# A change to a kernel

A Trainium2 kernel in raw Bass for eight cores. Each change is traced through the code before it is run; then its result is given, and at the end why.

## The inputs

From the reference program:

~~~python
D_MODEL = 1024
BATCH = 1
SEQ = 512
DEPTH = 1
DEC_BATCH = 8
DEC_SEQ = 1
PAST_LEN = 512
PAGE_SIZE = 128
HEAD_DIM = 64
HEADS_PER_GROUP = 4
DIL_GROUPS = ((128, 1), (512, 4), (2048, 16))
N_ATT_GROUPS = len(DIL_GROUPS)
ATT_WIDTH = N_ATT_GROUPS * HEADS_PER_GROUP * HEAD_DIM
ATT_OUT = HEADS_PER_GROUP * HEAD_DIM
QBLOCK = 128
POOL_WINDOWS = (2, 4, 8, 16)
N_POOL_GROUPS = len(POOL_WINDOWS)
POOL_WIDTH = D_MODEL // 2
POOL_GROUP = POOL_WIDTH // N_POOL_GROUPS
POOL_BUF = max(POOL_WINDOWS) - 1
SSM_WIDTH = D_MODEL // 2
SSM_GROUP_CH = 16
SSM_GROUPS = SSM_WIDTH // SSM_GROUP_CH
SSM_STATE = 64
N_BRANCH = 3
IN_COLS = 3 * ATT_WIDTH + POOL_WIDTH + SSM_WIDTH + N_BRANCH * D_MODEL
SPLIT_POINTS = (ATT_WIDTH, 2 * ATT_WIDTH, 3 * ATT_WIDTH,
                3 * ATT_WIDTH + POOL_WIDTH, 3 * ATT_WIDTH + POOL_WIDTH + SSM_WIDTH)
D_FF = ((8 * D_MODEL + 3 * 256 - 1) // (3 * 256)) * 256
ALPHA = (2 * DEPTH) ** 0.25
BETA = (8 * DEPTH) ** -0.25
LN_EPS = 1e-5
~~~

The reference program's inputs, by name, type and shape, before any split over the cores:

~~~text
x_prompt: float32 [1, 512, 1024]
x_sample: float32 [8, 1, 1024]
cache_k_w128: float32 [1, 8, 128, 4, 64]
cache_v_w128: float32 [1, 8, 128, 4, 64]
cache_k_w512: float32 [1, 8, 512, 4, 64]
cache_v_w512: float32 [1, 8, 512, 4, 64]
cache_k_w2048: float32 [1, 8, 512, 4, 64]
cache_v_w2048: float32 [1, 8, 512, 4, 64]
state_pool: float32 [1, 8, 15, 512]
state_ssm_re: float32 [1, 8, 32, 64]
state_ssm_im: float32 [1, 8, 32, 64]
w_in: float32 [1, 1024, 6400]
pool_w: float32 [1, 4, 128, 128]
pool_scale: float32 [1, 512]
ssm_lambda_re: float32 [1, 32, 64]
ssm_lambda_im: float32 [1, 32, 64]
ssm_b_re: float32 [1, 32, 64, 16]
ssm_b_im: float32 [1, 32, 64, 16]
ssm_c_re: float32 [1, 32, 16, 64]
ssm_c_im: float32 [1, 32, 16, 64]
ssm_d: float32 [1, 512]
ssm_log_step: float32 [1, 32]
ssm_w_glu: float32 [1, 512, 512]
w_br_att: float32 [1, 256, 1024]
w_br_pool: float32 [1, 512, 1024]
w_br_ssm: float32 [1, 512, 1024]
w_out: float32 [1, 1024, 1024]
ln1_g: float32 [1, 1024]
ln1_b: float32 [1, 1024]
ffn_w_gate: float32 [1, 1024, 2816]
ffn_w_up: float32 [1, 1024, 2816]
ffn_w_down: float32 [1, 2816, 1024]
ln2_g: float32 [1, 1024]
ln2_b: float32 [1, 1024]
~~~

## The kernel

This version passes the check below. Parts that the changes do not touch are left out, as marked.

~~~python
import math
from contextlib import ExitStack
import numpy as np
import concourse.bass as bass
from concourse import mybir
F32 = mybir.dt.float32
I32 = mybir.dt.int32
ALU = mybir.AluOpType
ACT = mybir.ActivationFunctionType
AX = mybir.AxisListType
P = 128
CORES = 8
D = 1024
SEQ, DEC = 512, 8
KD = D // P
FF = 2816
KF = FF // P
# ... lines 18 to 22 left out
PBUF = 15
MIX = 512
ATT = N_GROUPS * HEADS * E
COL_K, COL_V, COL_POOL, COL_SSM, COL_GATE = ATT, 2 * ATT, 3 * ATT, 3 * ATT + MIX, 3 * ATT + 2 * MIX
CH = 8
OWN = SEQ // CH
T = OWN + 1
# ... lines 30 to 39 left out
HALF_COLS, QUART = D // 2, D // 4
WIDE = HALF_COLS + QUART
PAIRS = 16
DKEYS = (P, P, PAST // DILATION[2])
DK = sum(DKEYS)
DCOLS = DK + N_GROUPS
# ... lines 46 to 70 stand in the diff
INDEX = {name: n for n, (name, _, _) in enumerate(GROUPS)}
BLOCKS_OF = {name: k * len(panels) for name, k, panels in GROUPS}
FIRST = {}
for _name, _, _ in GROUPS:
    FIRST[_name] = sum(BLOCKS_OF[n] for n in FIRST)
N_BLOCKS = sum(BLOCKS_OF.values())
# ... lines 77 to 86 stand in the diff
    if _name in ROWS:
        assert FIRST[_name] % CHUNK == 0 and BLOCKS_OF[_name] % CHUNK == 0
        for _c in range(FIRST[_name] // CHUNK, (FIRST[_name] + BLOCKS_OF[_name]) // CHUNK):
            TILED_CHUNK[_c] = len(TILED_CHUNK) + 1
# ... lines 91 to 97 stand in the diff
VEC = {}
for _name, _n in (("ln1_g", 8), ("ln1_b", 8), ("ln2_g", 8), ("ln2_b", 8), ("pool_scale", 4), ("ssm_d", 4), ("lam_re", 16),
                  ("lam_im", 16), ("log_step", 16), ("h0_re", 16), ("h0_im", 16), ("rfix", 8)):
# ... lines 101 to 113 stand in the diff
    for i in range(N_CHUNKS):
        if i in starts:
            free = list(range(n, n + starts[i])) + free
            n += starts[i]
        slots.append(free.pop(0))
        free.append(slots[-1])
    return slots
def build(nc, io):
    ctx = ExitStack()
    with ctx:
        place = [((nc.sbuf_base + 31) // 32) * 32]
        def region(size):
            where = place[0]
            place[0] += (size + 31) // 32 * 32
            return where
        def at(name, shape, dt=F32, offset=None):
            where = region(4 * int(np.prod(shape[1:]))) if offset is None else offset
            return nc.alloc_sbuf_tensor_at(name, shape, dt, offset=where)
        class Area:
            def __init__(self, size):
                self.start, self.next, self.end = region(size), 0, size
            def at(self, name, shape, dt=F32):
                t = at(name, shape, dt, self.start + self.next)
                self.next += (4 * int(np.prod(shape[1:])) + 31) // 32 * 32
                assert self.next <= self.end, (name, self.next)
                return t
        class Over:
            def __init__(self, start, end):
                self.next, self.end = start, end
            def at(self, name, shape):
                t = at(name, shape, F32, self.next)
                self.next += (4 * int(np.prod(shape[1:])) + 31) // 32 * 32
                assert self.next <= self.end, (name, self.next)
                return t
        ring_slots = [at(f"ring{n}", [P, CHUNK * P]) for n in range(RING0)]
# ... lines 149 to 155 stand in the diff
        std_t = at("std_t", [P, 2])
        rstd = at("rstd", [P, 2])
        eye2 = at("eye2", [P, P])
# ... lines 159 to 162 left out
        yp = at("yp", [P, 4, T])
        gel = at("gel", [P, 4, T])
        gtmp = at("gtmp", [P, 4, T])
        ys = at("ys", [P, 4, T])
        ya = at("ya", [P, 2, T])
# ... lines 168 to 179 left out
        early = Area(46 * 1024)
# ... lines 181 to 191 left out
        bt = early.at("bt", [P, 2, 4, P])
# ... lines 193 to 202 left out
        spool = at("spool", [PBUF, MIX])
        sel = at("sel", [PBUF, 4, T])
        ident = at("ident", [P, P])
        q_t = at("q_t", [P, 6, T])
        att = Area(41 * 1024)
# ... lines 208 to 213 left out
        pt = att.at("pt", [P, 2, 6 * P])
        kc = att.at("kc", [P, 2, DCOLS])
        cv = att.at("cv", [P, 3, 2 * P])
        qbd = att.at("qbd", [P, N_GROUPS, 2, HEADS])
# ... lines 218 to 231 stand in the diff
        def sem(name):
# ... lines 233 to 249 stand in the diff
            engine.wait_ge(drained[slot_of(name)], INDEX[name] // 2 + 1)
        def bank(name, n=0):
            return ps[:, 2 * slot_of(name) + n, :]
        def narrow(name, panels, width=T, first=0):
            return bank(name)[:, first:first + panels * width].rearrange("p (o t) -> p o t", o=panels)
        def both_banks(name, width=WIDE):
            return ps[:, 2 * slot_of(name):2 * slot_of(name) + 2, :].rearrange("p b c -> p (b c)")[:, 0:width]
        slots = chunk_slots()
        users = {}
# ... lines 259 to 269 stand in the diff
            def weights(i):
                turn = users[slots[i]].index(i)
                if turn:
                    before = users[slots[i]][turn - 1]
# ... lines 274 to 282 stand in the diff
                    sp.wait_ge(sem("h_done"), 4)
                    for t, src in ((g2, "g2"), (b2, "b2")):
                        sp.dma_start(t[:, :], io[src]).then_inc(sem("gb_in"), 16)
                sp.dma_start(ring_slots[slots[i]][:, :], io["stream"][i]).then_inc(sem(f"chunk_in{slots[i]}"), 16)
            def stack(ct):
                wait_drained(sp, f"U{ct}")
                sp.dma_start(io["scratch"][ct], u_ssm[:, ct, :]).then_inc(sem(f"u_out{ct}"), 16)
            def unstack(ct):
                sp.wait_ge(sem(f"u_out{ct}"), 16)
                sp.wait_ge(sem("stack_zeros"), 1)
# ... lines 293 to 298 left out
            half = CHUNK * P // 2
            sp.dma_start(ring_slots[0][:, 0:half], io["stream"][0][:, 0:half]).then_inc(sem("first_in"), 16)
            sp.dma_start(x[:, 0:2, :], io["x"][:, 0:2, :]).then_inc(sem("x_in0"), 16)
            for n in range(1, 4):
                sp.dma_start(x[:, 2 * n:2 * n + 2, :], io["x"][:, 2 * n:2 * n + 2, :]).then_inc(sem(f"x_in{n}"), 16)
            sp.dma_start(ring_slots[0][:, half:], io["stream"][0][:, half:]).then_inc(sem("chunk_in0"), 16)
# ... lines 305 to 317 left out
            for n in range(3):
                sp.wait_ge(sem("y_done"), n + 1)
                if n == 0:
                    sp.dma_start(io["out_yd"], yout[QUAD - 1::QUAD, HALF_COLS:]).then_inc(sem("y_sent"), 16)
                else:
                    part = slice(QUART * (n - 1), QUART * n)
                    sp.dma_start(io["out_y"][:, part], yout[:, part]).then_inc(sem("y_sent"), 16)
            sp.wait_ge(sem("y_sent"), 48)
        @block.gpsimd
        def _(pool):
            count = [0]
            tt = nc.gpsimd.tensor_tensor
            def link(ins):
                count[0] += 1
                ins.then_inc(sem("pool_seq"), 1)
                pool.wait_ge(sem("pool_seq"), count[0])
# ... lines 334 to 338 left out
            ins.then_inc(sem("stack_zeros"), 1)
            for n in range(4):
                pool.wait_ge(sem(f"x_in{n}"), 16)
# ... lines 342 to 349 stand in the diff
            for h in range(HEADS):
                r = slice(64 * (h % 2), 64 * (h % 2) + 64)
                ins = nc.gpsimd.tensor_copy(qbd[r, :, h // 2, h:h + 1],
# ... lines 353 to 361 left out
            wait_drained(pool, "POOL")
# ... lines 363 to 369 left out
        def _(pe):
            mm = nc.tensor.matmul
            def tr(out, in_):
                n = in_.partition_size()
                return nc.tensor.transpose(out, in_, ident[0:n, 0:n])
            def moves(name, j, k):
                if name[0] == "U" or name[:2] in ("K0", "V0"):
                    return [(x[:, k, 0:SPLIT], bank(name)[:, 0:SPLIT]), (x[:, k, SPLIT:COLS], bank(name, 1)[:, 0:COLS - SPLIT])]
                if name in ("K1", "V1"):
                    return [(x[:, k, PARTNER0:COLS], bank(name)[:, W1 * j:W1 * j + W1])]
# ... lines 380 to 451 stand in the diff
                        q = 2 * (k // 4) + g
                        mm(bank(name)[QUAD * q:QUAD * q + QUAD, P * (k % 4):P * (k % 4) + P], src[:, k, QUAD * g:QUAD * g + QUAD], eye2[:, :],
                           start=k % 4 == 0, stop=False, skip_group_check=True)
                for k in range(KD):
# ... lines 456 to 471 stand in the diff
                    ins = tr(ps[:, 5, P * b:P * b + P], xh[:, HALF_COLS + P * b:HALF_COLS + P * b + P])
                ins.then_inc(sem("x_turned"), 1)
                pe.wait_ge(sem("xh_done"), 2)
                for b, c in ((0, 4), (1, 6)):
                    tr(ps[:, c, 0:P], xh[:, P * b:P * b + P]).then_inc(sem("x_turned"), 1)
                wait_drained(pe, "OUT")
# ... lines 478 to 491 stand in the diff
                for kind, groups in ((0, 2), (1, TILES)):
                    ins = mm(ps[:, 5, 256 + 32 * kind:256 + 32 * kind + 6 * groups], same[:, kind, :],
                             rstat[:, kind, 0:groups, :].rearrange("p j s -> p (j s)"), start=True, stop=True)
                ins.then_inc(sem("stat_spread"), 1)
# ... lines 496 to 504 left out
            def state_in(ct):
# ... lines 506 to 509 left out
                for q in range(4):
                    for n in range(2):
                        c = 2 * T * (q % 2) + T * n
                        for g in range(2):
                            r = slice(E * g, E * g + E)
                            ins = mm(ps[r, 4 + q // 2, c:c + T], bt[:, n, q, r], ust[ct][:, 2 * q + g, :], start=True, stop=True)
# ... lines 516 to 523 stand in the diff
                    for hc in range(2):
                        src = v0[:, hc, P * kt:P * kt + P] if kt < 4 else (v1[:, hc, 0:P] if kt == 4 else v2[:, hc, 0:OWN])
                        n = OWN if kt == 5 else P
# ... lines 527 to 529 left out
            def scores(hc):
                if hc == 0:
                    pe.wait_ge(sem("vtok_copied"), 1)
                    wait_drained(pe, "KV2")
                    wait_drained(pe, "Q")
# ... lines 535 to 542 left out
            def turn(hc):
# ... lines 544 to 600 left out
            def pool_map():
                pe.wait_ge(sem("pt_copied"), 2)
                wait_drained(pe, "POOL")
# ... lines 604 to 607 left out
            def keep_warm(n):
                pe.wait_ge(sem("ones_set"), 1)
                for _ in range(n):
                    mm(ps[:, 6, 0:4 * T], ones[:, :], x_own[:, 0, 0:4, :].rearrange("p g t -> p (g t)"), start=True, stop=True)
            def warm_up():
                pe.wait_ge(sem("ones_set"), 1)
                for _ in range(IDLE["start"]):
# ... lines 615 to 637 stand in the diff
                    todo[s[0]](*s[1:])
            stats(1)
        @block.scalar
        def _(act):
            A = nc.scalar.activation
            def load(dst, src, name):
                act.dma_start(dst, src).then_inc(sem(name), 16)
# ... lines 645 to 649 left out
            A(par[:, 7, :], par[:, 5, :], ACT.Sin).then_inc(sem("sin_done"), 1)
            load(bb[:, :, :, :], io["b"], "b_in")
            load(ident[:, :], io["ident"], "ident_in")
            def loads(n):
# ... lines 654 to 668 left out
            def drain(name):
                wait_group(act, name)
                done = drained[slot_of(name)]
                if name[0] == "U" or name[:2] in ("K0", "V0"):
                    dst, n = {"U": u_ssm, "K": k0, "V": v0}[name[0]], int(name[-1])
# ... lines 674 to 677 left out
                    ins.then_inc(done, 1)
                elif name in ("K1", "V1"):
                    A((k1 if name == "K1" else v1)[:, :, :], narrow(name, 2, W1), ACT.Copy).then_inc(done, 1)
                elif name == "KV2":
                    A(k2[:, :, :], narrow(name, 2), ACT.Copy)
                    A(v2[:, :, :], narrow(name, 2, T, 2 * T), ACT.Copy).then_inc(done, 1)
                elif name == "Q":
                    A(q_t[:, :, :], narrow(name, 6), ACT.Copy).then_inc(done, 1)
                elif name == "POOL":
                    both = ps[:, 2 * slot_of(name):2 * slot_of(name) + 2, 0:4 * T].rearrange("p b (g w) -> p b g w", g=2)
# ... lines 688 to 694 stand in the diff
                act.wait_ge(sem("bt_turned"), ct + 1)
                if ct:
                    for g in range(2):
                        act.wait_ge(sem(f"v_formed{g}"), ct)
                A(bt[:, :, :, :].rearrange("p n q s -> p n (q s)"), ps[:, 6:8, :], ACT.Copy).then_inc(sem("bt_copied"), 1)
            def v_copy(ct):
# ... lines 701 to 704 left out
                A(vsb[:, :, :].rearrange("p (b q) c -> p b (q c)", b=2), ps[:, 4:6, 0:4 * T], ACT.Copy).then_inc(sem("v_copied"), 1)
            def vtok_copy():
# ... lines 707 to 709 left out
                A(v_tok[0:OWN, 5, :], ps[0:OWN, 6, 2 * P:4 * P], ACT.Copy).then_inc(sem("vtok_copied"), 1)
            def exp(hc):
# ... lines 712 to 714 left out
            def turned(hc):
# ... lines 716 to 718 left out
                A(pt[0:OWN, hc, 5 * P:6 * P], ps[0:OWN, 5, P:2 * P], ACT.Copy).then_inc(sem("pt_copied"), 1)
            def decode_exp():
# ... lines 721 to 723 left out
            def decode_turned():
# ... lines 725 to 728 left out
                A(cv[32:32 + N_GROUPS, 2, :], ps[32:32 + N_GROUPS, 7, P:3 * P], ACT.Copy).then_inc(sem("dp_copied"), 1)
            def ya_copy():
                act.wait_ge(sem("pv_formed"), 2)
                A(ya[:, :, :], ps[:, 4, 0:2 * T].rearrange("p (o t) -> p o t", o=2), ACT.Copy).then_inc(sem("ya_done"), 1)
            def gelu():
                act.wait_ge(sem("gel_in"), 1)
                A(gtmp[:, :, :], gtmp[:, :, :], ACT.Tanh, scale=math.sqrt(2 / math.pi)).then_inc(sem("gel_tanh"), 1)
            def std(n):
# ... lines 737 to 746 stand in the diff
                    for h in range(2):
                        k = 4 * h + b
# ... lines 749 to 790 stand in the diff
            V = nc.vector
            count = [0]
            told = {}
            def link(ins):
                count[0] += 1
                ins.then_inc(sem("dve_seq"), 1)
                dve.wait_ge(sem("dve_seq"), count[0])
            def tell(ins, name):
                told[name] = told.get(name, 0) + 1
                ins.then_inc(sem(name), 1)
                dve.wait_ge(sem(name), told[name])
# ... lines 802 to 818 left out
            def unit_square():
                both = par[:, PR:PR + 2, :]
# ... lines 821 to 828 left out
            def params():
# ... lines 830 to 833 left out
                def exp(out, a):
# ... lines 835 to 917 left out
            def scan(ct):
# ... lines 919 to 924 left out
                both = vsb[:, :, :].rearrange("p q (n c) -> p n q c", n=2)
# ... lines 926 to 934 left out
            def scores(hc):
# ... lines 936 to 953 left out
            def gelu():
                dve.wait_ge(sem("y_formed"), TILES)
# ... lines 956 to 964 left out
                tell(V.scalar_tensor_tensor(gel[:, :, :], gtmp[:, :, :], 1.0, gel[:, :, :], ALU.add, ALU.mult), "gel_done")
            def pool_scale():
                dve.wait_ge(sem("pm_formed"), 1)
                s = vec[:, VEC["pool_scale"]].unsqueeze(2).broadcast_to([P, 4, T])
                V.tensor_tensor(yp[:, :, :], ps[:, 5, 0:4 * T].rearrange("p (o t) -> p o t", o=4), s, ALU.mult).then_inc(sem("yp_done"), 1)
            def glu():
# ... lines 971 to 1009 stand in the diff
                V.bn_stats(stat[:, 0, :], bank(name)[:, 0:HALF_COLS])
                link(V.bn_stats(stat[:, 1, :], bank(name, 1)[:, 0:QUART]))
                tell(V.tensor_tensor(rstat[:, :, :, :], stat[:, :, :].unsqueeze(2).broadcast_to([P, 2, TILES, 6]),
                                     mask[:, :, :].unsqueeze(3).broadcast_to([P, 2, TILES, 6]), ALU.mult), "stat_done")
# ... lines 1014 to 1019 left out
            def norm_first():
                moments(0, "OUT")
                inverse(0)
                for i, part in enumerate(PARTS):
                    kind = 1 if i == 0 else 0
                    ins = V.tensor_scalar(xh[:, part], both_banks("OUT")[:, part], mv[:, kind, 0:1], rstd[:, kind:kind + 1],
                                          ALU.subtract, ALU.mult)
                    if i < 2:
                        ins.then_inc(sem("xh_done"), 1)
                    else:
                        ins.then_inc(drained[slot_of("OUT")], 1)
                view, dst = decode_column("x_turned", ps[:, 5, 0:2 * P], x1_t)
                g, b = (vec[:, VEC[f"ln1_{c}"]].rearrange("p (q b) -> p q b", q=TILES) for c in "gb")
                link(V.tensor_tensor(dst, view, g, ALU.mult))
                tell(V.tensor_tensor(dst, dst, b, ALU.add), "x1_dve")
                for b, c in ((1, 6), (3, 5)):
                    dve.wait_ge(sem("x_turned"), b + 2)
                    for h in range(2):
                        k = 4 * h + b
                        g, s = (vec[:, VEC[f"ln1_{v}"]][:, k:k + 1] for v in "gb")
                        ins = V.tensor_scalar(x1_t[:, k, 0:OWN], ps[:, c, OWN * h:OWN * h + OWN], g, s, ALU.mult, ALU.add)
                    ins.then_inc(sem("x1_dve"), 1)
            def swiglu(i):
# ... lines 1043 to 1055 stand in the diff
                for i, part in enumerate(PARTS):
                    kind = 1 if i == 0 else 0
                    V.scalar_tensor_tensor(yout[:, part], both_banks("DN")[:, part], mv[:, kind, 0:1], g2[:, part], ALU.subtract, ALU.mult
# ... lines 1059 to 1065 left out
            def averages():
                def step(s):
# ... lines 1068 to 1088 left out
                ins.then_inc(sem("xbar_done"), 1)
# ... lines 1090 to 1102 left out
            scores(0)
            scores(1)
            normalise(0)
            normalise(1)
# ... lines 1107 to 1117 stand in the diff
            norm_last()
def core_constants(core):
    j = np.arange(OWN)
    key_j, key_s = np.empty(SEQ, np.int64), np.empty(SEQ, np.int64)
# ... lines 1122 to 1129 left out
        at = 0
# ... lines 1131 to 1141 left out
    sel = np.zeros((PBUF, 4, T), np.float32)
# ... lines 1143 to 1165 left out
def core_inputs(core, a):
    xs = np.zeros((SEQ, D), np.float32)
    first = CH - 1 - core
# ... lines 1169 to 1198 left out
    return {n: np.ascontiguousarray(v, dtype=np.float32) for n, v in out.items()}
def weight_stream(a):
    blocks = []
# ... lines 1202 to 1208 stand in the diff
    s = np.concatenate(blocks).reshape(N_CHUNKS, CHUNK, P, P)
    return np.ascontiguousarray(s.transpose(0, 2, 1, 3).reshape(N_CHUNKS, P, CHUNK * P))
def kernel(**inputs):
# ... lines 1212 to 1219 left out
        return np.stack([r.results[c][name] for c in range(CORES)])
# ... lines 1221 to 1224 left out
    ys = joined("out_yd")
# ... lines 1226 to 1240 left out
~~~

## The check

Each version is built for the chip and then run in the instruction-level simulator with its race detector on. The run must end, and the outputs must be finite and agree with the reference within bounds. A version can fail by a data race, a semaphore race, a deadlock, NaN or inf, wrong values, a read of memory that it has not written, or a refusal by the build. The simulator fills memory that was never written with NaN and refuses most reads of bytes that still belong to an earlier tile.

## Change 1, to the kernel above

~~~diff
--- before.py
+++ after.py
@@ -46,25 +46,25 @@
 TILES = 4
 QUAD = P // TILES
 KORDER = (0, 4, 1, 5, 2, 6, 3, 7)
-FFW = 512
-N_FF = -(-FF // FFW)
+N_FF = KF // 2
 def group_table():
     win = "w_in"
     out = [(f"U{c}", KD, [(win, COL_SSM + P * c)]) for c in range(4)]
-    out += [(f"K0{h}", KD, [(win, COL_K + P * h)]) for h in range(2)]
-    out += [(f"V0{h}", KD, [(win, COL_V + P * h)]) for h in range(2)]
-    out += [("K1", KD, [(win, COL_K + 256 + P * h) for h in range(2)]),
-            ("V1", KD, [(win, COL_V + 256 + P * h) for h in range(2)]),
-            ("KV2", KD, [(win, c + 512 + P * h) for c in (COL_K, COL_V) for h in range(2)]),
-            ("Q", KD, [(win, P * n) for n in range(6)]),
-            ("POOL", KD, [(win, COL_POOL + P * g) for g in range(4)])]
-    for b, name in ((0, "GA"), (1, "GP"), (2, "GS")):
-        out += [(name, KD, [(win, COL_GATE + D * b + P * o) for o in range(8)])]
-    for name, w, k in (("BP", "w_br_pool", 4), ("GLU", "ssm_w_glu", 4), ("BA", "w_br_att", 2), ("BS", "w_br_ssm", 4), ("OUT", "w_out", KD)):
-        out += [(name, k, [(w, P * o) for o in range(4 if name == "GLU" else 8)])]
-    for i in range(N_FF - 1):
-        out += [(f"FF{i}", KD, [(w, FFW * i + P * q) for q in range(4) for w in ("ffn_w_gate", "ffn_w_up")])]
-    out += [(f"FF{N_FF - 1}", KD, [(w, FFW * (N_FF - 1) + P * h) for h in range(2) for w in ("ffn_w_gate", "ffn_w_up")])]
+    one = {f"{n}0{h}": (KD, [(win, c + P * h)]) for n, c in (("K", COL_K), ("V", COL_V)) for h in range(2)}
+    one["K1"] = (KD, [(win, COL_K + 256 + P * h) for h in range(2)])
+    one["V1"] = (KD, [(win, COL_V + 256 + P * h) for h in range(2)])
+    one["KV2"] = (KD, [(win, c + 512 + P * h) for c in (COL_K, COL_V) for h in range(2)])
+    one["Q"] = (KD, [(win, P * n) for n in range(6)])
+    one["POOL"] = (KD, [(win, COL_POOL + P * g) for g in range(4)])
+    for b, name in enumerate(("GA", "GP", "GS")):
+        for h in range(2):
+            one[f"{name}{h}"] = (KD, [(win, COL_GATE + D * b + 512 * h + P * o) for o in range(4)])
+    out += [(name, *one[name]) for name in ("K00", "Q", "K01", "K1", "V1", "V00", "KV2", "V01", "POOL", "GA0", "GA1", "GP0", "GP1", "GS0", "GS1")]
+    for name, w, k in (("BP0", "w_br_pool", 4), ("BP1", "w_br_pool", 4), ("BA0", "w_br_att", 2), ("GLU", "ssm_w_glu", 4),
+                       ("BA1", "w_br_att", 2), ("BS0", "w_br_ssm", 4), ("BS1", "w_br_ssm", 4)):
+        out += [(name, k, [(w, (512 if name[-1] == "1" else 0) + P * o) for o in range(4)])]
+    out += [("OUT", KD, [("w_out", P * o) for o in range(8)])]
+    out += [(f"FF{i}", KD, [(w, P * (2 * i + o)) for w in ("ffn_w_gate", "ffn_w_up") for o in range(2)]) for i in range(N_FF)]
     out += [("DN", KF, [("ffn_w_down", P * o) for o in range(8)])]
     return out
 GROUPS = group_table()
@@ -77,10 +77,7 @@
 CHUNK = 16
 N_CHUNKS = N_BLOCKS // CHUNK
 assert N_BLOCKS % CHUNK == 0
-ROWS = {name: (k, len(panels)) for name, k, panels in GROUPS
-        if name in ("GA", "GP", "GS", "BP", "BS", "BA", "OUT", "DN") or name[:2] == "FF"}
-def k_order(name):
-    return KORDER if name == "OUT" or name[:2] == "FF" else tuple(range(ROWS[name][0]))
+ROWS = {name: (k, len(panels)) for name, k, panels in GROUPS if name in ("OUT", "DN")}
 PANELS, PANEL_OF_CHUNK, TILED_CHUNK, LAST_TILED = {}, {}, {}, {}
 for _name, _k, _panels in GROUPS:
     _before = max(PANELS.values(), default=0)
@@ -91,7 +88,7 @@
             LAST_TILED[_name] = TILED_CHUNK[_c]
         PANELS[_name] = _before
     else:
-        PANELS[_name] = _before + max(len(_panels), 1)
+        PANELS[_name] = _before + len(_panels)
         for _j in range(len(_panels)):
             for _b in range(_k):
                 PANEL_OF_CHUNK[(FIRST[_name] + _j * _k + _b) // CHUNK] = _before + _j + 1
@@ -101,13 +98,12 @@
     _at = sum(s.stop - s.start for s in VEC.values())
     VEC[_name] = slice(_at, _at + _n)
 N_VEC = sum(s.stop - s.start for s in VEC.values())
-IDLE = {"start": 6, "m": 4, "x1": 4}
-AFTER = {"K01": [("bt", 0)], "V00": [("v", 0)], "V01": [("bt", 1)], "K1": [("v", 1)], "V1": [("bt", 2)], "KV2": [("v", 2)],
-         "Q": [("bt", 3)], "POOL": [("v", 3), ("vtok",)]}
-INSIDE = {("GA", 2): [("scores", 0)], ("GA", 6): [("scores", 1)], ("GP", 1): [("turn", 0)], ("GP", 4): [("turn", 1), ("dscores",)],
-          ("GS", 0): [("dturn",)], ("GS", 1): [("y",)], ("GS", 3): [("pm",)], ("GS", 4): [("pv",)]}
+IDLE = {"start": 6, "x1": 4}
+AFTER = {"K00": [("bt", 0)], "Q": [("v", 0), ("bt", 1)], "K01": [("v", 1)], "K1": [("bt", 2)], "V1": [("v", 2)], "V00": [("bt", 3)],
+         "KV2": [("v", 3)], "V01": [("vtok",)], "POOL": [("scores", 0)], "GA0": [("scores", 1)], "GA1": [("turn", 0)],
+         "GP0": [("turn", 1), ("dscores",)], "GP1": [("y",)], "GS0": [("dturn",)], "GS1": [("pm",), ("pv",)]}
 RING0 = 7
-AREAS = {"u": (9, 1), "x": (13, 2), "early": (25, 5)}
+AREAS = {"u": (9, 1), "x": (18, 2), "early": (27, 5)}
 def chunk_slots():
     free, slots, n = list(range(RING0)), [], RING0
     starts = {first: count for first, count in AREAS.values()}
@@ -149,7 +145,7 @@
         vec = at("vec", [P, N_VEC])
         ones = at("ones", [P, P])
         small = at("small", [P, 32])
-        tg = at("tg", [P, 3, WIDE])
+        tg = at("tg", [P, 24, T])
         stat = at("stat", [P, 2, 6])
         rstat = at("rstat", [P, 2, TILES, 6])
         mv = at("mv", [P, 2, 2])
@@ -218,14 +214,14 @@
         vd = att.at("vd", [P, 2, N_GROUPS])
         ptd = att.at("ptd", [P, 3, HEADS])
         late = Over(att.start, att.start + att.end)
-        z, wide, m = (late.at(n, [P, WIDE]) for n in ("z", "wide", "m"))
-        m_t = late.at("m_t", [P, KD, T])
+        z = late.at("z", [P, KD, T])
+        m = late.at("m", [P, KD, T])
+        wide = late.at("wide", [P, 4, T])
         xh = late.at("xh", [P, WIDE])
         x1_t = late.at("x1_t", [P, KD, T])
         f_t = late.at("f_t", [P, KF, T])
+        ft, fa = (late.at(n, [P, 2, 2 * T]) for n in ("ft", "fa"))
         yout = late.at("yout", [P, WIDE])
-        again = Over(att.start, att.start + 3 * 4 * WIDE)
-        ft, fa, fo = (again.at(n, [P, 2, 3 * P]) for n in ("ft", "fa", "fo"))
         assert place[0] <= nc.sbuf_usable_end, place[0]
         ps = ctx.enter_context(nc.psum_tensor("ps", [P, 8, 512], F32))
         sems = {}
@@ -233,17 +229,20 @@
             if name not in sems:
                 sems[name] = ctx.enter_context(nc.semaphore(name))
             return sems[name]
-        panel_done = sem("panel_done")
+        panel_done = [sem("panel_done0"), sem("panel_done1")]
         drained = [sem("drained0"), sem("drained1")]
         tile_done = [sem(f"tile_done{q}") for q in range(TILES)]
         def wait_tiles(engine, n):
             for q in range(TILES):
                 engine.wait_ge(tile_done[q], n)
+        def wait_panels(engine, n):
+            for g in range(2):
+                engine.wait_ge(panel_done[g], n)
         def wait_group(engine, name):
             if name in ROWS:
                 wait_tiles(engine, LAST_TILED[name])
             else:
-                engine.wait_ge(panel_done, PANELS[name])
+                wait_panels(engine, PANELS[name])
         def slot_of(name):
             return INDEX[name] % 2
         def wait_drained(engine, name):
@@ -259,11 +258,6 @@
         for i, n in enumerate(slots):
             users.setdefault(n, []).append(i)
         own = x_own[:, :, 0, :]
-        def ff_part(name, up):
-            if name == f"FF{N_FF - 1}":
-                both = ps[:, 2 * slot_of(name):2 * slot_of(name) + 2, 0:2 * P]
-                return both[:, :, P * up:P * up + P]
-            return both_banks(name).rearrange("p (a s c) -> p a s c", a=3, s=2)[:, :, up, :]
         block = ctx.enter_context(nc.Block())
         @block.sync
         def _(sp):
@@ -274,9 +268,9 @@
                     if before in TILED_CHUNK:
                         wait_tiles(sp, TILED_CHUNK[before])
                     else:
-                        sp.wait_ge(panel_done, PANEL_OF_CHUNK[before])
+                        wait_panels(sp, PANEL_OF_CHUNK[before])
                 elif i == AREAS["x"][0]:
-                    sp.wait_ge(panel_done, PANELS["V1"])
+                    wait_group(sp, "V01")
                     sp.wait_ge(sem("xbar_done"), 1)
                     sp.wait_ge(sem("own_done"), 1)
                 elif i == AREAS["early"][0]:
@@ -342,8 +336,8 @@
             nc.gpsimd.tensor_copy(own, x[:, :, OWN0:COLS]).then_inc(sem("own_done"), 1)
             pool.wait_ge(sem("ident_in"), 16)
             nc.gpsimd.tensor_scalar(eye2[:, :], ident[:, :], 2.0 * ALPHA, None, ALU.mult).then_inc(sem("eye_done"), 1)
+            wait_drained(pool, "V01")
             wait_drained(pool, "KV2")
-            wait_drained(pool, "Q")
             for g, (k, v, c) in enumerate(((k0, v0, SEQ), (k1, v1, 2 * OWN), (k2, v2, OWN))):
                 nc.gpsimd.tensor_copy(kc[:, :, DK + g:DK + g + 1], k[:, :, c:c + 1])
                 link(nc.gpsimd.tensor_copy(vd[:, :, g:g + 1], v[:, :, c:c + 1]))
@@ -380,72 +374,67 @@
                 if name == "POOL":
                     out = bank(name, j // 2)[:, 2 * T * (j % 2):2 * T * (j % 2) + 2 * T]
                     return [(x_own[:, k, 0:j + 2:j + 1, :], out.rearrange("p (n t) -> p n t", n=2))]
-                col = gel[:, k, :] if name == "GLU" else own[:, k, :]
-                return [(col, bank(name)[:, T * j:T * j + T])]
+                src = {"GLU": gel, "BP": yp, "BS": ys, "BA": ya, "FF": x1_t}.get(name.rstrip("0123456789"), own)
+                return [(src[:, k, :], bank(name)[:, T * j:T * j + T])]
             def start_group(name):
                 n = INDEX[name]
                 if n >= 2:
                     pe.wait_ge(drained[n % 2], n // 2)
             def gemm(name, blocks, panels):
                 start_group(name)
+                def halves(out, w, col, first, last):
+                    return [mm(out[64 * g:64 * g + 64], w[:, 64 * g:64 * g + 64], col, start=first, stop=last, skip_group_check=name == "POOL")
+                            for g in range(2)]
                 for j in range(panels):
-                    for k in range(blocks):
+                    for i, k in enumerate(KORDER if name == "FF0" else range(blocks)):
                         b = FIRST[name] + j * blocks + k
-                        i = b // CHUNK
+                        c = b // CHUNK
                         if b == 0:
                             pe.wait_ge(sem("first_in"), 16)
                         elif b % CHUNK == 0 or b == CHUNK // 2:
-                            pe.wait_ge(sem(f"chunk_in{slots[i]}"), 16 * (users[slots[i]].index(i) + 1))
+                            pe.wait_ge(sem(f"chunk_in{slots[c]}"), 16 * (users[slots[c]].index(c) + 1))
                         if name == "U0" and k % 2 == 0:
                             pe.wait_ge(sem(f"x_in{k // 2}"), 16)
-                        w = ring_slots[slots[i]][:, P * (b % CHUNK):P * (b % CHUNK) + P]
+                        if name == "FF0" and j == 0 and i % 2 == 0:
+                            pe.wait_ge(sem("x1_dve"), 1)
+                            pe.wait_ge(sem(("x1_act", "x1_dve")[i // 2 % 2]), (1, 2, 2, 3)[i // 2])
+                        w = ring_slots[slots[c]][:, P * (b % CHUNK):P * (b % CHUNK) + P]
                         for col, out in moves(name, j, k):
-                            ins = mm(out, w, col, start=k == 0, stop=k == blocks - 1, skip_group_check=name == "POOL")
+                            done = halves(out, w, col, i == 0, i == blocks - 1)
+                        if i == blocks - 1 and name != "POOL":
+                            for g in range(2):
+                                done[g].then_inc(panel_done[g], 1)
                     if name == "POOL":
-                        ins = mm(moves(name, j, 0)[0][1][:, 1, :], spool[:, P * j:P * j + P], sel[:, j, :], start=False, stop=True,
-                                 skip_group_check=True)
-                    ins.then_inc(panel_done, 1)
+                        done = halves(moves(name, j, 0)[0][1][:, 1, :], spool[:, P * j:P * j + P], sel[:, j, :], False, True)
+                        for g in range(2):
+                            done[g].then_inc(panel_done[g], 1)
             def tiled(name):
                 start_group(name)
                 blocks, panels = ROWS[name]
-                n = P * panels
-                half = n // 2
+                half = P * panels // 2
                 dec = QUART
-                src = {"BP": yp, "BS": ys, "BA": ya, "OUT": m_t, "DN": f_t}.get(name, x1_t if name[:2] == "FF" else own)
-                seeded = name in ("OUT", "DN")
-                if seeded:
-                    pe.wait_ge(sem("eye_done"), 1)
-                    residual(name, own if name == "OUT" else x1_t)
-                order = k_order(name)
-                for i, k in enumerate(order):
-                    b = FIRST[name] + i * panels
+                src = {"OUT": m, "DN": f_t}[name]
+                pe.wait_ge(sem("eye_done"), 1)
+                residual(name, own if name == "OUT" else x1_t)
+                for k in range(blocks):
+                    b = FIRST[name] + k * panels
                     c = b // CHUNK
                     if b % CHUNK == 0:
                         pe.wait_ge(sem(f"chunk_in{slots[c]}"), 16 * (users[slots[c]].index(c) + 1))
-                    if name == "OUT" and i % 4 == 0:
-                        pe.wait_ge(sem("mt_act"), 1)
-                        pe.wait_ge(sem("mt_dve"), i // 4 + 1)
-                    if name == "FF0" and i % 2 == 0:
-                        pe.wait_ge(sem("x1_dve"), 1)
-                        pe.wait_ge(sem(("x1_act", "x1_dve")[i // 2 % 2]), (1, 2, 2, 3)[i // 2])
-                    if name == "DN" and k % 4 == 0:
-                        if k == 4 * (N_FF - 1):
-                            turn_f(N_FF - 1)
-                        pe.wait_ge(sem("ft_done"), k // 4 + 1)
-                    w = ring_slots[slots[c]][:, P * (b % CHUNK):P * (b % CHUNK) + n]
-                    first, last = i == 0 and not seeded, i == blocks - 1
+                    if name == "OUT" and k % 4 == 0:
+                        pe.wait_ge(sem("m_done"), k // 4 + 1)
+                    if name == "DN" and k % 2 == 0:
+                        wait_drained(pe, f"FF{k // 2}")
+                    w = ring_slots[slots[c]][:, P * (b % CHUNK):P * (b % CHUNK) + P * panels]
                     for q in range(TILES):
                         h, g = q // 2, q % 2
                         mm(bank(name)[QUAD * q:QUAD * q + QUAD, 0:half], src[:, k, QUAD * g:QUAD * g + QUAD], w[:, half * h:half * h + half],
-                           start=first, stop=last, skip_group_check=seeded)
+                           start=False, stop=k == blocks - 1, skip_group_check=True)
                     for q in range(TILES):
-                        at_ = half * (q // 2) if name == f"FF{N_FF - 1}" else dec * q
-                        ins = mm(bank(name, 1)[QUAD * q:QUAD * q + QUAD, 0:dec], src[:, k, T - QUAD:T], w[:, at_:at_ + dec],
-                                 start=first, stop=last, skip_group_check=seeded)
+                        ins = mm(bank(name, 1)[QUAD * q:QUAD * q + QUAD, 0:dec], src[:, k, T - QUAD:T], w[:, dec * q:dec * q + dec],
+                                 start=False, stop=k == blocks - 1, skip_group_check=True)
                         if (b + panels) % CHUNK == 0:
                             ins.then_inc(tile_done[q], 1)
-                    for s in INSIDE.get((name, i), []):
-                        todo[s[0]](*s[1:])
             def residual(name, src):
                 for k in range(KD):
                     for g in range(2):
@@ -456,16 +445,6 @@
                     q = k // 2
                     mm(bank(name, 1)[QUAD * q:QUAD * q + QUAD, P * (k % 2):P * (k % 2) + P], src[:, k, T - QUAD:T], eye2[:, :],
                        start=k % 2 == 0, stop=False, skip_group_check=True)
-            def turn_m():
-                pe.wait_ge(sem("m_done"), 1)
-                for b in range(2):
-                    ins = tr(ps[:, 5, P * b:P * b + P], m[:, HALF_COLS + P * b:HALF_COLS + P * b + P])
-                ins.then_inc(sem("m_turned"), 1)
-                for n, c in enumerate((4, 6)):
-                    pe.wait_ge(sem("m_done"), n + 2)
-                    for b in range(2):
-                        ins = tr(ps[:, c, P * b:P * b + P], m[:, 2 * P * n + P * b:2 * P * n + P * b + P])
-                    ins.then_inc(sem("m_turned"), 1)
             def turn_x():
                 pe.wait_ge(sem("xh_done"), 1)
                 for b in range(2):
@@ -478,14 +457,6 @@
                 tr(ps[:, 7, 0:P], xh[:, 2 * P:3 * P]).then_inc(sem("x_turned"), 1)
                 pe.wait_ge(sem("x1_dve"), 1)
                 tr(ps[:, 5, 0:P], xh[:, 3 * P:4 * P]).then_inc(sem("x_turned"), 1)
-            def turn_f(i):
-                wait_drained(pe, f"FF{i}")
-                if i >= 2:
-                    pe.wait_ge(sem("ft_done"), i - 1)
-                c = 6 + i % 2
-                for b in range(3 if i < N_FF - 1 else 2):
-                    ins = tr(ps[:, c, P * b:P * b + P], fo[:, i % 2, P * b:P * b + P])
-                ins.then_inc(sem("f_turned"), 1)
             def stats(n):
                 pe.wait_ge(sem("same_in"), 32)
                 pe.wait_ge(sem("stat_done"), n + 1)
@@ -516,8 +487,8 @@
                             if q == 3 and n == 1:
                                 ins.then_inc(sem(f"v_formed{g}"), 1)
             def vtok():
-                wait_drained(pe, "V1")
                 wait_drained(pe, "KV2")
+                wait_drained(pe, "V01")
                 pe.wait_ge(sem("v_copied"), 4)
                 pe.wait_ge(sem("bt_copied"), 4)
                 for kt in range(6):
@@ -615,23 +586,18 @@
                     mm(ps[:, 6, 0:P], ones[:, :], ones[:, :], start=True, stop=True)
             todo = {"bt": turn_b, "v": state_in, "vtok": vtok, "scores": scores, "turn": turn, "dscores": decode_scores,
                     "dturn": decode_turn, "y": ssm_out, "pv": att_out, "pm": pool_map}
-            needs = {"KV2": [("own_done", 1)], "POOL": [("xbar_done", 1), ("const_in", 32)], "BP": [("yp_done", 1)], "GLU": [("gel_done", 1)],
-                     "BA": [("ya_done", 1)], "BS": [("ys_done", 1)]}
+            needs = {"Q": [("own_done", 1)], "POOL": [("xbar_done", 1), ("const_in", 32)], "BP0": [("yp_done", 1)],
+                     "BA0": [("ya_done", 1)], "GLU": [("gel_done", 1)], "BS0": [("ys_done", 1)]}
             warm_up()
             for name, blocks, panels in GROUPS:
                 for s, v in needs.get(name, []):
                     pe.wait_ge(sem(s), v)
+                if name == "FF0":
+                    stats(0)
+                    keep_warm(IDLE["x1"])
+                    turn_x()
                 if name in ROWS:
-                    if name == "FF0":
-                        stats(0)
-                        keep_warm(IDLE["x1"])
-                        turn_x()
                     tiled(name)
-                    if name == "BS":
-                        keep_warm(IDLE["m"])
-                        turn_m()
-                    if name[:2] == "FF" and name != "FF0":
-                        turn_f(int(name[2:]) - 1)
                 else:
                     gemm(name, blocks, len(panels))
                 for s in AFTER.get(name, []):
@@ -688,7 +654,8 @@
                     A(upool[:, :, :].rearrange("p (b g) t -> p b g t", g=2), both[:, :, :, 0:T], ACT.Copy)
                     A(diff[:, :, :].rearrange("p (b g) t -> p b g t", g=2), both[:, :, :, T:2 * T], ACT.Copy).then_inc(done, 1)
                 elif name[0] == "G" and name != "GLU":
-                    A(tg[:, "APS".index(name[1]), :], both_banks(name), ACT.Tanh, scale=0.5).then_inc(done, 1)
+                    n = 8 * "APS".index(name[1]) + 4 * int(name[-1])
+                    A(tg[:, n:n + 4, :], narrow(name, 4), ACT.Tanh, scale=0.5).then_inc(done, 1)
                 elif name == "GLU":
                     A(gtmp[:, :, :], narrow(name, 4), ACT.Tanh, scale=0.25).then_inc(done, 1)
             def bt_copy(ct):
@@ -737,10 +704,6 @@
                 A(small[:, 16:17], small[:, 0:1], ACT.Sqrt)
                 act.wait_ge(sem("var_done"), n + 1)
                 A(std_t[:, :], mv[:, :, 1], ACT.Sqrt, bias=small[:, 0:1]).then_inc(sem("std_done"), 1)
-            def m_copy():
-                act.wait_ge(sem("m_turned"), 2)
-                A(m_t[:, :, 0:OWN].rearrange("p (h b) t -> p b h t", h=2)[:, 0:2],
-                  ps[:, 4, 0:2 * P].rearrange("p (b h t) -> p b h t", b=2, h=2), ACT.Copy).then_inc(sem("mt_act"), 1)
             def x1_copy():
                 for b, c in ((0, 4), (2, 7)):
                     act.wait_ge(sem("x_turned"), b + 2)
@@ -749,42 +712,21 @@
                         g, s = (vec[:, VEC[f"ln1_{v}"]][:, k:k + 1] for v in "gb")
                         ins = A(x1_t[:, k, 0:OWN], ps[:, c, OWN * h:OWN * h + OWN], ACT.Identity, bias=s, scale=g)
                     ins.then_inc(sem("x1_act"), 1)
-            def f_tanh(i):
-                name = f"FF{i}"
-                wait_group(act, name)
-                if i >= 2:
-                    wait_drained(act, f"FF{i - 2}")
-                src = ff_part(name, 0)
-                dst = ft[:, i % 2, 0:src.shape[1] * P].rearrange("p (a c) -> p a c", c=P)
-                A(dst, src, ACT.Tanh, scale=0.5).then_inc(sem("f_tanh"), 1)
-            def f_copy(i):
-                act.wait_ge(sem("f_turned"), i + 1)
-                c = 6 + i % 2
-                if i < N_FF - 1:
-                    A(f_t[:, 4 * i:4 * i + 4, 0:OWN].rearrange("p (h b) t -> p b h t", h=2),
-                      ps[:, c, 0:2 * P].rearrange("p (b h t) -> p b h t", b=2, h=2), ACT.Copy)
-                    A(f_t[:, 4 * i:4 * i + 4, OWN:T], ps[:, c, 2 * P:3 * P].rearrange("p (q r) -> p q r", q=TILES)[:, :, QUAD - 1:QUAD],
-                      ACT.Copy).then_inc(sem("ft_done"), 1)
-                else:
-                    A(f_t[:, 4 * i:4 * i + 2, 0:OWN], ps[:, c, 0:P].rearrange("p (h t) -> p h t", h=2), ACT.Copy)
-                    A(f_t[:, 4 * i:4 * i + 2, OWN:T], ps[:, c, P:2 * P].rearrange("p (h r) -> p h r", h=2)[:, :, QUAD - 1:QUAD],
-                      ACT.Copy).then_inc(sem("ft_done"), 1)
-            for step in ("U0", (loads, 0), "U1", (loads, 1), "U2", (loads, 2), "U3", (loads, 3), "K00", "K01", (bt_copy, 0), "V00", (v_copy, 0), "V01", (bt_copy, 1),
-                         "K1", (v_copy, 1), "V1", (bt_copy, 2), "KV2", (v_copy, 2), "Q", (bt_copy, 3), "POOL", (v_copy, 3),
-                         (vtok_copy,), (exp, 0), (exp, 1), "GA", (turned, 0), (turned, 1), (decode_exp,), "GP",
-                         (decode_turned,), (gelu,), (ya_copy,), "GS", "GLU"):
+            for step in ("U0", (loads, 0), "U1", (loads, 1), "U2", (loads, 2), "U3", (loads, 3), "K00", (bt_copy, 0), "Q", (v_copy, 0),
+                         (bt_copy, 1), "K01", (v_copy, 1), "K1", (bt_copy, 2), "V1", (v_copy, 2), "V00", (bt_copy, 3), "KV2", (v_copy, 3),
+                         "V01", (vtok_copy,), "POOL", (exp, 0), "GA0", (exp, 1), "GA1", (turned, 0), "GP0", (turned, 1), (decode_exp,),
+                         "GP1", (gelu,), "GS0", (decode_turned,), "GS1", (ya_copy,), "GLU"):
                 if isinstance(step, str):
                     drain(step)
                 else:
                     step[0](*step[1:])
-            m_copy()
             std(0)
             x1_copy()
             for i in range(N_FF):
-                f_tanh(i)
-                if i:
-                    f_copy(i - 1)
-            f_copy(N_FF - 1)
+                wait_group(act, f"FF{i}")
+                if i >= 2:
+                    wait_drained(act, f"FF{i - 2}")
+                A(ft[:, i % 2, :], bank(f"FF{i}")[:, 0:2 * T], ACT.Tanh, scale=0.5).then_inc(sem("f_tanh"), 1)
             std(1)
         @block.vector
         def _(dve):
@@ -971,39 +913,26 @@
                 wait_drained(dve, "GLU")
                 tell(V.scalar_tensor_tensor(ys[:, :, :], gtmp[:, :, :], 1.0, gel[:, :, :], ALU.add, ALU.mult), "ys_done")
             def branch(name):
+                h = int(name[-1])
                 wait_group(dve, name)
-                n = "APS".index(name[1])
-                wait_drained(dve, ("GA", "GP", "GS")[n])
-                done = drained[slot_of(name)]
-                if name == "BP":
+                wait_drained(dve, f"G{name[1:]}")
+                n = 8 * "APS".index(name[1]) + 4 * h
+                gate, out, done = tg[:, n:n + 4, :], slice(4 * h, 4 * h + 4), drained[slot_of(name)]
+                if name == "BP0":
                     dve.wait_ge(sem("pv_formed"), 2)
                     dve.wait_ge(sem("kv_sent"), 16 * 6)
-                    V.scalar_tensor_tensor(z[:, :], tg[:, n, :], 1.0, both_banks(name), ALU.add, ALU.mult).then_inc(done, 1)
-                    wait_drained(dve, name)
-                if name == "BA":
-                    V.scalar_tensor_tensor(wide[:, :], tg[:, n, :], 1.0, both_banks(name), ALU.add, ALU.mult).then_inc(done, 1)
-                    wait_drained(dve, name)
-                    link(V.tensor_tensor(z[:, :], wide[:, :], z[:, :], ALU.add))
-                if name == "BS":
-                    for i, part in enumerate(PARTS):
-                        ins = V.scalar_tensor_tensor(wide[:, part], tg[:, n, part], 1.0, both_banks(name)[:, part], ALU.add, ALU.mult)
-                        if i < 2:
-                            link(ins)
-                        else:
-                            ins.then_inc(done, 1)
-                            wait_drained(dve, name)
-                        tell(V.scalar_tensor_tensor(m[:, part], wide[:, part], 0.25, z[:, part], ALU.mult, ALU.add), "m_done")
+                dst = z[:, out, :] if name[1] == "P" else wide[:, :, :]
+                V.scalar_tensor_tensor(dst, gate, 1.0, narrow(name, 4), ALU.add, ALU.mult).then_inc(done, 1)
+                wait_drained(dve, name)
+                if name[1] == "A":
+                    link(V.tensor_tensor(z[:, out, :], wide[:, :, :], z[:, out, :], ALU.add))
+                if name[1] == "S":
+                    tell(V.scalar_tensor_tensor(m[:, out, :], wide[:, :, :], 0.25, z[:, out, :], ALU.mult, ALU.add), "m_done")
             PARTS = (slice(HALF_COLS, WIDE), slice(0, QUART), slice(QUART, HALF_COLS))
             def decode_column(ready, src, dst):
                 dve.wait_ge(sem(ready), 1)
                 view = src.rearrange("p (b q r) -> p q b r", b=2, q=TILES)[:, :, :, QUAD - 1]
                 return view, dst[:, :, T - 1].rearrange("p (q b) -> p q b", q=TILES)
-            def m_copy():
-                view, dst = decode_column("m_turned", ps[:, 5, 0:2 * P], m_t)
-                V.tensor_copy(dst, view).then_inc(sem("mt_dve"), 1)
-                dve.wait_ge(sem("m_turned"), 3)
-                V.tensor_copy(m_t[:, :, 0:OWN].rearrange("p (h b) t -> p b h t", h=2)[:, 2:4],
-                              ps[:, 6, 0:2 * P].rearrange("p (b h t) -> p b h t", b=2, h=2)).then_inc(sem("mt_dve"), 1)
             def moments(n, name):
                 dve.wait_ge(sem("same_in"), 32)
                 wait_group(dve, name)
@@ -1043,13 +972,9 @@
                 name = f"FF{i}"
                 dve.wait_ge(sem("f_tanh"), i + 1)
                 wait_group(dve, name)
-                gate, up = ff_part(name, 0), ff_part(name, 1)
-                a = gate.shape[1]
-                t_, s_, o_ = (t[:, i % 2, 0:a * P].rearrange("p (a c) -> p a c", c=P) for t in (ft, fa, fo))
-                link(V.scalar_tensor_tensor(s_, t_, 1.0, gate, ALU.add, ALU.mult))
-                if i >= 2:
-                    dve.wait_ge(sem("f_turned"), i - 1)
-                V.tensor_tensor(o_, s_, up, ALU.mult).then_inc(drained[slot_of(name)], 1)
+                link(V.scalar_tensor_tensor(fa[:, i % 2, :], ft[:, i % 2, :], 1.0, bank(name)[:, 0:2 * T], ALU.add, ALU.mult))
+                V.tensor_tensor(f_t[:, 2 * i:2 * i + 2, :], fa[:, i % 2, :].rearrange("p (o t) -> p o t", o=2), narrow(name, 2, T, 2 * T),
+                                ALU.mult).then_inc(drained[slot_of(name)], 1)
             def norm_last():
                 moments(1, "DN")
                 dve.wait_ge(sem("gb_in"), 32)
@@ -1107,11 +1032,13 @@
             decode()
             gelu()
             pool_scale()
-            branch("BP")
+            branch("BP0")
+            branch("BP1")
+            branch("BA0")
             glu()
-            branch("BA")
-            branch("BS")
-            m_copy()
+            branch("BA1")
+            branch("BS0")
+            branch("BS1")
             norm_first()
             for i in range(N_FF):
                 swiglu(i)
@@ -1202,7 +1129,7 @@
     for name, k, panels in GROUPS:
         if name in ROWS:
             by_panel = [a[w][0][:, c:c + P].reshape(k, 1, P, P) for w, c in panels]
-            blocks.append(np.concatenate(by_panel, axis=1)[list(k_order(name))].reshape(-1, P, P))
+            blocks.append(np.concatenate(by_panel, axis=1).reshape(-1, P, P))
         else:
             for w, c in panels:
                 blocks.append(a[w][0][:, c:c + P].reshape(k, P, P))
~~~

### Trace

1. Hunks in order.
- Group table: gates and branches split into halves, FF into 11 groups of four panels, K/V/Q reordered. `ROWS` keeps only OUT and DN.
- `AFTER` replaces `INSIDE`; `AREAS` becomes x (18,2), early (27,5).
- `tg` becomes [P,24,T]. `z`, `m`, `wide`, `ft`, `fa` get new shapes; `m_t`, `fo` and `again` go.
- `panel_done` becomes two semaphores, waited by `wait_panels`.
- SP waits V01 before area x; Pool waits V01 and KV2.
- `gemm` issues 64-column halves; `tiled` serves only OUT and DN. `turn_m`, `turn_f`, `m_copy`, `f_copy` go.
- ACT order, `branch`, `swiglu`, DVE order and the weight packing follow.

2. Block counts. U takes 0–31, K00 32, Q 40–87, K01 88, K1 96, V1 112, V00 128, KV2 136, V01 168, POOL 176, GA0 208, GS1 368–399. BP0 400, BP1 416, BA0 432, GLU 440, BA1 456, BS0 464, BS1 480, OUT 496, FF0 560, DN 912, end 1088. This gives 68 chunks exactly; 496/16 = 31 and 912/16 = 57, so the tiled assertions hold. Late area: 2080+2080+1056+3072+2080+5728+1056+1056+3072 = 21280 bytes, against 41984.

3. Do `halves` give a legal accumulation? Each writes 64 partitions, two whole quadrants, from a 64-column stationary slice. The Trainium skill's PSUM page says that groups in different quadrants of one bank are independent and that `first_mm` clears only written quadrants of that bank. Panel j+1 starts after panel j has finished, so a cleared bit costs nothing. POOL's last pair has start False on columns its panel has just set. For U0 the two outputs lie in two banks; `done` belongs to the second, and matmuls finish in program order (TensorE page), with each half carrying its own increment.

4. Does each half-semaphore agree with `PANELS`? Both get one increment per panel: at `i == blocks - 1`, or after the spool pair for POOL. BA0 has two blocks and increments at i = 1. Chunk 2 holds K00 and Q's panel 0, and takes Q's panel number; chunk 35 holds FF0 panels 0 and 1. Both counts agree.

5. FF0 uses KORDER while its blocks are packed in natural order. b = 560 + 8j + k, and k selects both weight and column, so the sum is only reordered; start and stop use i. The chunk wait fires at k = 0, which KORDER puts first: j=0 gives b=560, j=2 gives 576. Columns: i=0 waits x1_act 1 (k 0,4), i=2 x1_dve 2 (1,5), i=4 x1_act 2 (2,6), i=6 x1_dve 3 (3,7). The decode column is covered by x1_dve 1. Every value of `x1_t` is waited for.

6. Slot counts. Indices: K00 4, Q 5, K01 6, K1 7, V1 8, V00 9, KV2 10, V01 11, POOL 12, GA0 13 … GS1 18, BP0 19, BP1 20, BA0 21, GLU 22, BA1 23, BS0 24, BS1 25, OUT 26, FF0 27, FF10 37, DN 38. Could ACT and DVE increments of one `drained` mix? On slot 0, GS1 (ACT) makes 10, BP1 (DVE) 11, GLU (ACT) 12, BS0 (DVE) 13. GLU's `start_group` waits 11 and BS0's waits 12, so PE orders each pair. DN waits 19, which FF9 supplies.

7. Engine orders. PE: K00, bt0, Q, v0, bt1, K01, v1, K1, bt2, V1, v2, V00, bt3, KV2, v3, V01, vtok, POOL, scores0. ACT copies in the same sequence. Then PE runs GA0, scores1, GA1, turn0, GP0, turn1, dscores, GP1, y, GS0, dturn, GS1, pm, pv. ACT runs exp0, GA0, exp1, GA1, turned0, GP0, turned1, decode_exp, GP1, gelu, GS0, decode_turned, GS1, ya_copy, GLU. No printed wait makes a cycle: DVE's gelu follows `decode()`, whose ACT side precedes GP1. The swap of y before dturn rests on the bodies of `ssm_out`, `decode_turn` and `decode`, which are left out.

8. Moved waits. `vtok` waits KV2 (drained0 ≥ 6) and V01 (drained1 ≥ 6), covering V1 and V00. Pool's two waits cover every K and V copy and Q's. Q is now the first reader of `own`, and its need `own_done` moved with it. KV2 follows Q on PE.

9. Area x: can chunk 18 overwrite a live x? The last PE reader is now V01, and SP waits for it plus xbar_done and own_done. Chunks 0–17 hold blocks to 287, so V01 at 168–175 does not need chunk 18. Area early still waits `h_done` 4; SP's placing of `stack` and `unstack` is left out, and v0 now precedes chunk 5's K01.

10. Branches. BP0 waits pv_formed 2 and kv_sent 96 before writing `z`, the first late tile. The gates land at `tg` 8·branch+4h and are waited as `G{name[1:]}`. Each `wide` write is followed by `wait_drained` on that name; the add is linked before BA1 reuses `wide`. GLU sits between BA0 and BA1 on both PE and DVE, and BS0 needs ys_done. m_done becomes 1 after BS0 and 2 after BS1; OUT waits 1 at k=0 and 2 at k=4. `m` is already feature-on-partition, so no turn is needed.

11. SwiGLU. ACT reads columns 0:130 of the group's bank; DVE waits `f_tanh` before it reads, so the two do not meet in a bank. Each DVE instruction has one PSUM input. `ft` and `fa` reuse at i+2 is held by `wait_drained(act, FF{i-2})` and the f_tanh wait. DN at k=0 waits FF0 (drained1 ≥ 14), at k=10 FF5, at k=20 FF10 (≥ 19), so `f_t` is complete before each read. Scale factors match the removed form.

12. Banks 4–7 after the removals: bank 5's earlier reader finished at yp_done, bank 4's at ya_done; `keep_warm` on bank 6 comes after stats(0), which waits stat_done. `turn_x` is unchanged, and FF1 into bank 0 waits OUT's third part through drained0 ≥ 14.

13. Weighing. No printed line yields a fault. The riskiest access is PE reading `x1_t` in KORDER during FF0, closed by `pe.wait_ge(sem("x1_dve"), 1)` and `pe.wait_ge(sem(("x1_act", "x1_dve")[i // 2 % 2]), (1, 2, 2, 3)[i // 2])`. What remains is the reordering of y and dturn across unseen bodies, a possible deadlock or bank race. The forecast is that the version passes.

Verdict before the run: it passes the check (chance of passing: 77 in 100).

### Result

The version passed the check. It also gave the right result on a Trainium2 chip.

## Why change 1 passed

A near version failed with a data race:

~~~text
RaceCondition: Single-core race (core 0)
READ(x_own_80) without proper synchronization with prior op WRITE(x_own_80) which is Pool instruction #12, but this READ is only synchronized with Pool instructions through #7.
Prior Instruction I-405 :  PL TensorCopy wait:S[x_in3]>=16 out=[dt.float32@x_own_80_set:[[2600, 128], [325, 8], [1, 65]]] in=[dt.float32@x_79_set+448:[[4104, 128], [513, 8], [1, 65]]]  update:S[own_done]++1
[cut]
~~~

From that version to this one:

~~~diff
--- before.py
+++ after.py
@@ -125,5 +125,4 @@
         def at(name, shape, dt=F32, offset=None):
             where = region(4 * int(np.prod(shape[1:]))) if offset is None else offset
-            print(name, where, 4*int(np.prod(shape[1:])))
             return nc.alloc_sbuf_tensor_at(name, shape, dt, offset=where)
         class Area:
@@ -224,5 +223,4 @@
         ft, fa = (late.at(n, [P, 2, 2 * T]) for n in ("ft", "fa"))
         yout = late.at("yout", [P, WIDE])
-        print('used to',place[0],'of',nc.sbuf_usable_end,'early',early.start,early.start+early.next,early.start+early.end,'late',late.next,late.end)
         assert place[0] <= nc.sbuf_usable_end, place[0]
         ps = ctx.enter_context(nc.psum_tensor("ps", [P, 8, 512], F32))
@@ -589,5 +587,5 @@
             todo = {"bt": turn_b, "v": state_in, "vtok": vtok, "scores": scores, "turn": turn, "dscores": decode_scores,
                     "dturn": decode_turn, "y": ssm_out, "pv": att_out, "pm": pool_map}
-            needs = {"KV2": [("own_done", 1)], "POOL": [("xbar_done", 1), ("const_in", 32)], "BP0": [("yp_done", 1)],
+            needs = {"Q": [("own_done", 1)], "POOL": [("xbar_done", 1), ("const_in", 32)], "BP0": [("yp_done", 1)],
                      "BA0": [("ya_done", 1)], "GLU": [("gel_done", 1)], "BS0": [("ys_done", 1)]}
             warm_up()
~~~

The easiest place to break was the first TensorE read of `own` on the "Q" group. The table now puts Q right after K00 and before KV2. `moves` falls through to `own` for Q, so its matmuls stream `x_own`, which Pool fills with `nc.gpsimd.tensor_copy(own, x[:, :, OWN0:COLS]).then_inc(sem("own_done"), 1)`. The line that keeps it right is `needs = {"Q": [("own_done", 1)], ...`. TensorE runs its groups in program order, so this one wait also covers KV2 and the gates.

The near version had `"KV2": [("own_done", 1)]` there. Its message names a READ of `x_own_80` not ordered after Pool instruction #12, the TensorCopy that does `S[own_done]++1`. The reader is cut from the message; it is likely a Q matmul, since in that version Q came ahead of the only PE wait on `own_done` in `needs`. In the kernel before the change the KV2 key was sound, because KV2 preceded Q in `group_table`.

The deciding rule comes from the message and the skill's overview: engines synchronise only through semaphores, so a read on TensorE needs a semaphore wait that covers Pool's write, directly or through another engine. The chip run gave the right result for this version; the near version on the chip is not run.

The trace in hindsight. The forecast was right. Step 8 decided it: "Q is now the first reader of `own`, and its need `own_done` moved with it", the exact line in which the near version differs. Step 13 ranked the FF0 read of `x1_t` as riskiest instead; the near run points to `own`. Recounted block starts, chunk totals, the late area's 21280 bytes and the drained counts agree with the code. Steps 7 and 9 rested on left-out bodies (`ssm_out`, `decode_turn`, `decode`, the placing of `unstack`); the pass settles, for the simulator, that they neither deadlock nor race.

To carry over. When a change reorders work on one engine, find the new first reader of each buffer another engine writes and check that the wait on that writer's semaphore moved to it.
